# A change to a kernel

A Trainium2 kernel in raw Bass. Each change is traced through the code before it is run; then its result is given, and at the end why.

## The inputs

From the reference program:

~~~python
D_MODEL = 1024
BATCH = 1
SEQ = 256
DEPTH = 2
CHUNK = 64
N_MIXERS = 3
ALPHA = (2.0 * DEPTH) ** 0.25
BETA = (8.0 * DEPTH) ** -0.25
LN_EPS = 1e-5
RMS_EPS = 1e-6
SC_WIDTH = 3
MLA_HEADS = 8
QK_NOPE = 128
QK_ROPE = 64
V_HEAD = 128
Q_LORA = 3 * D_MODEL // 8
KV_LORA = D_MODEL // 4
ROPE_THETA = 10000.0
Q_BLOCK = 128
CONF_WIDTH = 31
D_FF = 4 * D_MODEL
N_A = len(range(0, DEPTH, N_MIXERS))
N_B = len(range(1, DEPTH, N_MIXERS))
N_C = len(range(2, DEPTH, N_MIXERS))
N_A_LAYERS = DEPTH // 2
N_B_LAYERS = DEPTH - N_A_LAYERS
EPS = 1e-6
D_RNN = D_MODEL
RG_HEADS = 4
RG_BLOCK = D_RNN // RG_HEADS
CONV_W = 4
RG_C = 8.0
HEAD_DIM = 128
N_HEADS = D_MODEL // HEAD_DIM
D_ATT = N_HEADS * HEAD_DIM
MOBA_BLOCK = 256
MOBA_TOPK = 3
Q_CHUNK = 16
NEG_INF = -1e30
_drawn_inputs = setup_inputs
def setup_inputs(seed=0):
    out = dict(first_inputs(seed))
    for name, value in second_inputs(seed + 1).items():
        if name != "x":
            out[name + "_2"] = value
    return out
def setup_inputs(seed=0):
    import zlib
    import numpy as np
    out = dict(_drawn_inputs(seed))
    spreads = {}
    factors = {'mla_g_q': 8.0,
     'mla_g_kv': 8.0,
     'mla_w_uk': 2.856,
     'norm_g_2': 8.0,
     'rg_conv_b_2': 7.553,
     'rg_b_a_2': 8.0,
     'rg_b_x_2': 8.0,
     'kv_norm_g_2': 8.0,
     'kv_mod_b_2': 8.0,
     'final_norm_g_2': 2.82}
    for name, (base, spread) in spreads.items():
        noise = np.random.default_rng([zlib.crc32(name.encode()), seed]).standard_normal(out[name].shape)
        drawn = base * np.exp(spread * noise) if base else spread * noise
        out[name] = jnp.asarray(drawn.astype(out[name].dtype))
    for name, factor in factors.items():
        out[name] = (out[name] * factor).astype(out[name].dtype)
    return out
~~~

## The kernel

This version passes the check below. Parts that the changes do not touch are left out, as marked.

~~~python
from contextlib import ExitStack
import concourse.bass as bass
import numpy as np
from concourse import mybir
F32 = mybir.dt.float32
F32R = mybir.dt.float32r
ALU = mybir.AluOpType
ACT = mybir.ActivationFunctionType
AXX = mybir.AxisListType.X
P = 128
SEQ, D, D_FF = 256, 1024, 4096
TB = SEQ // P
KT = D // P
# ... lines 14 to 16 left out
QT, CT = Q_LORA // P, KV_LORA // P
RG_C = 8.0
ALPHA = 4.0 ** 0.25
LN_EPS, RMS_EPS = 1e-5, 1e-6
NEG_INF = -1e30
GT = 2
FFG = D_FF // (GT * P)
MXG = D // (GT * P)
SCMODS = 2
NMOD = 2 * FFG
PIECE = 2048
RAW = 3
RING = 6
# ... lines 30 to 33 left out
FILL = 3
GROUPS = {"sc": MXG, "ff0": FFG, "mla": MXG, "ff1": FFG, "rg": MXG, "mo": MXG}
# ... lines 36 to 38 left out
    def add(phase, kind, n, cols=PIECE):
# ... lines 40 to 88 left out
    return phase in ("ff0", "ff1") and (kind == "up" and g >= 2 or kind == "down" and g == FFG - 1)
# ... lines 90 to 100 left out
def unit_table():
# ... lines 102 to 118 left out
    t.extend([("mla", "k", 0), ("mla", "k", 1), ("mla", "tq", 1), ("mla", "kpe"), ("mla", "k", 2), ("mla", "k", 3)])
    attention("mla", ("qn", "qp"))
    t.extend(("ff1", g) for g in range(FFG))
    t.extend([("gate", 0, 0), ("rg", "u", 0), ("rg", "u", 1), ("gate", 0, 1)])
    t.extend(("rg", kind, g) for g in range(MXG) for kind in "axg")
    t.extend(("mo", "v", b, n) for b in range(TB) for n in range(2))
    t.extend(("mo", "k", g) for g in range(MXG))
    attention("mo", "qg")
# ... lines 127 to 132 stand in the diff
def down_table():
    t = []
    for phase, groups in GROUPS.items():
        t.extend((phase, g, b) for g in range(groups - TAIL[phase]) for b in range(TB))
        t.extend((phase, g, b) for b in range(TB) for g in range(groups - TAIL[phase], groups))
    return t
DN = {key: n for n, key in enumerate(down_table())}
def last_unit(phase, kind, n):
    if kind == "up":
        return (phase, n)
    if phase == "mla" and kind == "q":
        return ("mla", "qp", n)
# ... lines 145 to 151 stand in the diff
    "relu": {"ff0": FFG, "ff1": FFG},
    "hidden_high": HIDDEN,
    "hidden_low": {p: n - FILL * (p in ("ff0", "ff1")) for p, n in HIDDEN.items()},
    "token_hidden": {"ff0": FILL, "ff1": FILL},
    "turned": {"ff0": FILL, "ff1": FILL},
# ... lines 157 to 163 stand in the diff
    "staged_0": {p: TB for p in SCALED},
    "staged_1": {p: TB for p in SCALED},
    "queries_staged": {"rs2": TB},
    "queries_high": {"rs2": 2 * TB + 1},
    "queries_low": {"rs2": 2 * TB + 1},
# ... lines 169 to 173 left out
def nth(signal, phase, i=0):
    count = 0
    if signal == "rstd_ready":
        phase, i = {"ln3": ("ln3", 2 * i), "rs1": ("ln3", 2 * i + 1)}.get(phase, (phase, i))
    for p, n in SIGNALS[signal].items():
        if p == phase:
            return count + i + 1
        count += n
    raise KeyError((signal, phase))
# ... lines 183 to 192 left out
def build(nc, weights, x_in, cols_in, consts_in, rows_in, out):
    with ExitStack() as ctx:
        def sb(name, shape, dt=F32):
            return ctx.enter_context(nc.sbuf_tensor(name, shape, dt))
        raw = sb("raw", [P, RAW, PIECE])
        w_high = sb("w_high", [P, RING, PIECE], F32R)
        w_low = sb("w_low", [P, RING, PIECE], F32R)
        x = sb("x", [P, TB, D])
        z = sb("z", [P, TB, D])
        xT_h = sb("xT_h", [P, KT, SEQ], F32R)
        xT_l = sb("xT_l", [P, KT, SEQ], F32R)
        stage = sb("stage", [P, 2, 512])
        rows = sb("rows", [P, 2, D])
        consts = sb("consts", [P, 2 * P + 2 * SEQ])
        ones = sb("ones", [P, P])
        cols = sb("cols", [P, NCOL])
        modcol = sb("modcol", [P, 2 * NMOD])
        buf_a = sb("buf_a", [P, 2, 512])
        buf_b = sb("buf_b", [P, 2, 512])
        hT_h = sb("hT_h", [P, HRING * GT, SEQ], F32R)
# ... lines 213 to 219 stand in the diff
        kT_f, area_f = flat(kT), flat(area)
        c_row, c_half = kT_f[:, 1024:], area_f[:, 1024:]
        stats = small[:, 0:48].rearrange("p (b n) -> p b n", b=2 * TB)
        mv = small[:, 48:56].rearrange("p (b n) -> p b n", b=2 * TB)
        ve = small[:, 56:60]
        rstd = small[:, 60:64]
# ... lines 226 to 231 stand in the diff
        def col(name, n=0):
            return cols[:, COL[name] + n:COL[name] + n + 1]
        def colrange(name, n=KT, start=0):
            return cols[:, COL[name] + start:COL[name] + start + n]
        def mcol(name, n):
# ... lines 237 to 239 left out
        Y = [[ctx.enter_context(nc.psum_tensor(f"Y{b}{h}", [P, 512], F32)) for h in range(2)] for b in range(TB)]
        bank = [ctx.enter_context(nc.psum_tensor(f"bank{n}", [P, 512], F32)) for n in range(PBANKS)]
        modulation = {"rs1": (lambda kt: A0[:, kt:kt + 1], lambda kt: mcol("shift0", kt)),
                      "rs2kv": (lambda kt: AK[:, kt:kt + 1], lambda kt: mcol("kv_shift", kt)),
                      "rs2": (lambda kt: A1[:, kt:kt + 1], lambda kt: mcol("shift1", kt))}
        def tok(b):
            return slice(b * P, (b + 1) * P)
        def sem(name):
            return ctx.enter_context(nc.semaphore(name))
        raw_in = [sem(f"raw_in{n}") for n in range(RAW)]
        half_high, half_low = sem("half_high"), sem("half_low")
        w_high_ready = sem("w_high_ready")
        raw_done = sem("raw_done")
        product = sem("product")
        transposed = sem("transposed")
        summed = sem("summed")
        evacuated = [sem(f"evacuated{n}") for n in range(PBANKS)]
        latent = sem("latent")
        c_in, c_tanh, mod_ready = sem("c_in"), sem("c_tanh"), sem("mod_ready")
        S = {name: sem(name) for name in SIGNALS}
        relu, hidden_high, hidden_low = S["relu"], S["hidden_high"], S["hidden_low"]
        x_in_done = [sem(f"x_in_done{b}") for b in range(TB)]
        part_in = [sem(f"part_in{n}") for n in range(3)]
        ident_in_done, consts_in_done, cols_in_done = sem("ident_in_done"), sem("consts_in_done"), sem("cols_in_done")
        gain_in, shift_in, key_turn_in = sem("gain_in"), sem("shift_in"), sem("key_turn_in")
        ones_ready, lam_exp_in, lam_exp = sem("ones_ready"), sem("lam_exp_in"), sem("lam_exp")
        prm_ready, diag_ready = sem("prm_ready"), sem("diag_ready")
        kpe_ready, lora_ready, lora_high, lora_low, rope_ready = sem("kpe_ready"), sem("lora_ready"), sem("lora_high"), sem("lora_low"), sem("rope_ready")
        u_ready, conv_ready, uc_high, uc_low = sem("u_ready"), sem("conv_ready"), sem("uc_high"), sem("uc_low")
        gate_tanh, decay_ready, ratio_ready, root_ready = sem("gate_tanh"), sem("decay_ready"), sem("ratio_ready"), sem("root_ready")
# ... lines 270 to 275 stand in the diff
        def await_product(eng, *key):
            eng.wait_ge(product, UN[key] + 1)
        def u_bank(g):
            return Y[g // 2][g % 2]
        def await_evacuated(eng, *key):
            eng.wait_ge(evacuated[UN[key] % PBANKS], UN[key] // PBANKS + 1)
        def evacuates(*key):
# ... lines 283 to 285 left out
        def await_piece_used(eng, n):
            phase, kind, i = PIECES[n][0]
            if kind == "down":
                eng.wait_ge(summed, DN[phase, i, TB - 1] + 1)
# ... lines 290 to 315 left out
        def _(sp):
            def load_row(slot, which, semaphore):
                sp.dma_start(rows[:, slot, :], rows_in[which, :].partition_broadcast(P)).then_inc(semaphore, 16)
            for b in range(TB):
                sp.dma_start(x[:, b, :], x_in[b * P:(b + 1) * P, :]).then_inc(x_in_done[b], 16)
                if b == 0:
                    sp.dma_start(ident, consts_in[:, 0:P]).then_inc(ident_in_done, 16)
            half = PIECE // 2
            first, second = (weights[n * P * PIECE:(n + 1) * P * PIECE].rearrange("(p n) -> p n", p=P) for n in range(2))
            sp.dma_start(raw[:, 0, 0:512], first[:, 0:512]).then_inc(part_in[0], 16)
            sp.dma_start(raw[:, 0, 512:half], first[:, 512:half]).then_inc(part_in[1], 16)
            sp.dma_start(raw[:, 0, half:], first[:, half:]).then_inc(raw_in[0], 16)
            sp.dma_start(raw[:, 1, 0:half], second[:, 0:half]).then_inc(part_in[2], 16)
            sp.dma_start(raw[:, 1, half:], second[:, half:]).then_inc(raw_in[1], 16)
            start = 0
            for s, (kind, n) in enumerate(STREAM):
                if s >= RAW:
                    sp.wait_ge(raw_done, s - RAW + 1)
                src = weights[start:start + P * WIDTH[s]].rearrange("(p n) -> p n", p=P)
                if s >= 2:
                    sp.dma_start(raw[:, s % RAW, 0:WIDTH[s]], src).then_inc(raw_in[s % RAW], 16)
                start += P * WIDTH[s]
                if s == 2:
                    sp.dma_start(cols[:, :], cols_in).then_inc(cols_in_done, 16)
                    sp.dma_start(c_row, rows_in[9, :].partition_broadcast(P)).then_inc(c_in, 16)
                if s == RAW:
                    sp.dma_start(consts[:, P:], consts_in[:, P:2 * P + 2 * SEQ]).then_inc(consts_in_done, 16)
                key = PIECES[n][0] if kind == "w" else None
                which = {("sc", "down", 0): 0, ("ff0", "up", 8): 1, ("ff1", "up", 0): 2, ("ff1", "up", 8): 3}.get(key)
                if key == ("mla", "uk", 0):
                    await_evacuated(sp, "ff0", FFG - 1)
                    sp.dma_start(buf_a[:, 1, 2 * P:], consts_in[:, 2 * P + 2 * SEQ:]).then_inc(key_turn_in, 16)
                if which is not None:
                    if which in (1, 3):
                        sp.wait_ge(S["x_ready"], nth("x_ready", f"ln{which - 1}", 2 * TB - 1))
                    if which == 2:
                        await_product(sp, "mla", "S", HEADS - 1)
                        sp.dma_start(c_row, rows_in[9, :].partition_broadcast(P)).then_inc(c_in, 16)
                    load_row(0, 2 * which, gain_in)
# ... lines 355 to 365 stand in the diff
            mm = nc.tensor.matmul
            issued = [0, 0]
            def open_unit(*key):
                u = UN[key]
# ... lines 370 to 372 left out
            def in_order(*key):
                assert UN[key] == issued[0], (key, UNITS[issued[0]])
                issued[0] += 1
            def await_piece(n):
                pe.wait_ge(raw_done, AT["w", n] + 1)
            def await_xT(phase, b, q):
                pe.wait_ge(S["xT_low"], nth("xT_low", phase, 2 * b + q))
            def up_tile(dst, n, tile, kts, xh, xl, fresh=None):
                for kt in range(kts):
# ... lines 382 to 387 left out
                    high, low = w_high[:, n % RING, c:c + P], w_low[:, n % RING, c:c + P]
# ... lines 389 to 403 left out
            def up_block(dst, n, b, fresh, part=range(KT)):
                await_piece(n)
                o = dst[:, b * SEQ:(b + 1) * SEQ]
                high, low = (w[:, n % RING, :].rearrange("p (t k c) -> p t k c", t=GT, k=KT) for w in (w_high, w_low))
# ... lines 408 to 414 left out
            def turn(phase, g):
                pe.wait_ge(S["token_hidden"], nth("token_hidden", phase, g))
# ... lines 417 to 421 left out
            def token_major(dst, n, kts, width, c0, stride, b, xh, xl, first, final, fresh=None):
                for kt in range(kts):
                    if fresh and kt % 4 == 0:
                        await_xT(fresh, b, kt // 4)
                    c = kt * stride + c0
                    high, low = w_high[:, n % RING, c:c + width], w_low[:, n % RING, c:c + width]
                    mm(dst, xh[:, kt, tok(b)], high, start=first and kt == 0, stop=False)
                    mm(dst, xh[:, kt, tok(b)], low, start=False, stop=False)
                    last = mm(dst, xl[:, kt, tok(b)], high, start=False, stop=final and kt == kts - 1)
                return last
            def across(n, key, kts, width, c0=0, stride=None, xh=xT_h, xl=xT_l, blocks=range(TB)):
                dst = open_unit(*key)
                await_piece(n)
                for i, b in enumerate(blocks):
                    last = token_major(dst[:, i * width:(i + 1) * width], n, kts, width, c0, stride or width, b, xh, xl, True, True)
                in_order(*key)
                last.then_inc(product, 1)
            def down(phase, g, b, th=hT_h, tl=hT_l):
                assert DN[phase, g, b] == issued[1]
                issued[1] += 1
                n = PI[phase, "down", g]
                if th is hT_h:
                    t0 = hslot(phase, g)
                    if phase in ("ff0", "ff1") and g < FILL:
                        await_evacuated(pe, phase, g)
                    else:
                        pe.wait_ge(hidden_low, nth("hidden_low", phase, g - FILL * (phase in ("ff0", "ff1"))))
                else:
                    for h in (GT * g, GT * g + 1) if phase == "mla" else ():
                        await_evacuated(pe, phase, "O", h)
                    if phase == "mo":
                        pe.wait_ge(S["o_low"], nth("o_low", phase, GT * g + GT - 1))
                    th, tl, t0 = head_tiles(phase, GT * g)
                await_piece(n)
                for t in range(GT):
                    first, final = g == 0 and t == 0, g == GROUPS[phase] - 1 and t == GT - 1
                    high = [w_high[:, n % RING, t * D + h * 512:t * D + (h + 1) * 512] for h in range(2)]
                    low = [w_low[:, n % RING, t * D + h * 512:t * D + (h + 1) * 512] for h in range(2)]
                    for h in range(2):
                        mm(Y[b][h][:, :], th[:, t0 + t, tok(b)], high[h], start=first, stop=False)
                        mm(Y[b][h][:, :], th[:, t0 + t, tok(b)], low[h], start=False, stop=False)
                    for h in range(2):
                        last = mm(Y[b][h][:, :], tl[:, t0 + t, tok(b)], high[h], start=False, stop=final)
                last.then_inc(summed, 1)
            def tail(phase, th=hT_h, tl=hT_l, early=None):
                for b in range(TB):
                    for g in range(GROUPS[phase] - TAIL[phase], GROUPS[phase]):
                        if early and b and g == GROUPS[phase] - 1:
                            early()
                        down(phase, g, b, th, tl)
            def transposes(name, src, signal=None, blocks=range(TB), z_name=None):
                for b in blocks:
                    for q in range(2):
                        if signal:
                            pe.wait_ge(S[signal], nth(signal, name, 2 * b + q))
                        if z_name:
                            pe.wait_ge(S["z_ready"], nth("z_ready", z_name, 2 * b + q))
                        for i in range(4):
                            kt = 4 * q + i
                            last = nc.tensor.transpose(Y[b][q][:, i * P:(i + 1) * P], src[:, b, kt * P:(kt + 1) * P], ident)
                        last.then_inc(transposed, 1)
            def feed_forward(phase, fresh, early=None):
                first = [open_unit(phase, g) for g in range(FILL)]
# ... lines 485 to 488 left out
                for g in range(FILL):
                    in_order(phase, g)
                    up_block(first[g], PI[phase, "up", g], 1, fresh).then_inc(product, 1)
# ... lines 492 to 500 left out
            def gate_row(layer, n):
# ... lines 502 to 505 left out
                mm(dst[:, :], ones[:, :], diag[:, n * 512:(n + 1) * 512], start=True, stop=True).then_inc(product, 1)
# ... lines 507 to 522 left out
            def values(phase, heads, between=lambda: None):
                v = z if phase == "mla" else area_v
                for h in heads:
                    dst = open_unit(phase, "PT", h)
                    pe.wait_ge(S["probs"], nth("probs", phase, TB * h + 1))
# ... lines 528 to 534 left out
                for h in heads:
# ... lines 536 to 540 left out
                    mm(dst[:, P:SEQ], v[:, 1, h * P:(h + 1) * P], pT[:, SEQ:SEQ + P], start=False, stop=True).then_inc(product, 1)
# ... lines 542 to 658 left out
            up_block(inputs[0], PI["rg", "u", 0], 1, "rs1").then_inc(product, 1)
# ... lines 660 to 662 left out
            up_block(inputs[1], PI["rg", "u", 1], 1, "rs1", quarter[1]).then_inc(product, 1)
# ... lines 664 to 702 left out
            def project_moba(g):
                for kind in "qg":
                    n, dst = PI["mo", kind, g], open_unit("mo", kind, g)
                    await_piece(n)
                    for tile in range(GT):
                        for kt in range(KT):
# ... lines 709 to 712 left out
                            high, low = w_high[:, n % RING, c:c + P], w_low[:, n % RING, c:c + P]
                            mm(o, high, xh[:, kt, :], start=kt == 0, stop=False)
                            mm(o, high, xl[:, kt, :], start=False, stop=False)
                            last = mm(o, low, xh[:, kt, :], start=False, stop=kt == KT - 1)
                    in_order("mo", kind, g)
                    last.then_inc(product, 1)
            def await_q_moba(g):
                await_evacuated(pe, "mo", "q", g)
                if g == 0:
                    for b, n in ((0, 1), (1, 0), (1, 1)):
                        await_evacuated(pe, "mo", "v", b, n)
# ... lines 724 to 740 stand in the diff
        @block.gpsimd
        def _(pool):
            chain = [0]
            def link(instruction):
                chain[0] += 1
                instruction.then_inc(pool_chain, 1)
                pool.wait_ge(pool_chain, chain[0])
            nc.gpsimd.memset(ones[:, :], 1.0).then_inc(ones_ready, 1)
            link(nc.gpsimd.memset(minus_half, -0.5))
            def roots(*names, blocks=range(TB)):
                for b, name in [(b, name) for b in blocks for name in names]:
                    if name in SQUARES:
                        pool.wait_ge(S["squares"], nth("squares", name, 2 * b + 1))
                        link(nc.gpsimd.tensor_scalar(ve[:, b:b + 1], ssum[:, 2 * b:2 * b + 1], ssum[:, 2 * b + 1:2 * b + 2],
                                                     RMS_EPS * D, ALU.add, ALU.add))
                        nc.gpsimd.tensor_tensor(rstd[:, b:b + 1], ve[:, b:b + 1], minus_half[:, 0:1], ALU.pow)\
                            .then_inc(S["rstd_ready"], 1)
                    else:
                        pool.wait_ge(S["var_ready"], nth("var_ready", name, b))
                        root(slice(b, b + 1), mv[:, b, 1:2], LN_EPS)
            def root(n, src, epsilon):
                link(nc.gpsimd.tensor_scalar(ve[:, n], src, 1.0, epsilon, ALU.mult, ALU.add))
                nc.gpsimd.tensor_tensor(rstd[:, n], ve[:, n], minus_half[:, 0:n.stop - n.start], ALU.pow)\
                    .then_inc(S["rstd_ready"], 1)
# ... lines 765 to 771 left out
            roots("ln0")
            roots("ln1")
            for b in range(TB):
                for i in range(2):
                    n = TB * i + b
                    pool.wait_ge(S["var_ready"], nth("var_ready", "latent", 2 * b + i))
                    root(slice(n, n + 1), msq[:, n:n + 1], RMS_EPS)
            roots("ln2")
            roots("ln3", "rs1", blocks=[0])
            pool.wait_ge(mod_ready, 1)
            diagonals(0, 0)
            roots("ln3", blocks=[1])
            diagonals(0, 1)
            roots("rs1", blocks=[1])
            roots("rs2")
# ... lines 787 to 796 stand in the diff
            def split_ahead(key, ahead=AHEAD):
                while done[0] < len(PIECES) and done[0] <= PI[key] + ahead:
                    n = done[0]
                    s = AT["w", n]
                    if n == 1:
                        part_high(2, 1, 0, PIECE // 2)
                    act.wait_ge(raw_in[s % RAW], 16 * (s // RAW + 1))
                    if n >= RING:
                        await_piece_used(act, n - RING)
                    start = PIECE // 2 if n <= 1 else 0
                    nc.scalar.copy(w_high[:, n % RING, start:COLS[n]], raw[:, s % RAW, start:COLS[n]]).then_inc(w_high_ready, 1)
                    done[0] += 1
            def hidden_high_of(phase, g):
# ... lines 810 to 812 left out
                elif g >= back:
                    act.wait_ge(summed, DN[phase, g - back, TB - 1] + 1)
                t0 = hslot(phase, g)
                src = buf_b[:, g % 2, :].rearrange("p (t s) -> p t s", t=GT)
                nc.scalar.copy(hT_h[:, t0:t0 + GT, :], src).then_inc(hidden_high, 1)
            def turned_high(phase, g):
                act.wait_ge(S["turned"], nth("turned", phase, g))
                src = bank_of(phase, g)[:, :].rearrange("p (t s) -> p t s", t=GT)
                nc.scalar.copy(hT_h[:, hslot(phase, g):hslot(phase, g) + GT, :], src).then_inc(hidden_high, 1)
            def norm_transposed(name, blocks=range(TB)):
                for b in blocks:
                    for q in range(2):
                        await_transposed(act, name, b, q)
                        src = Y[b][q][:, :].rearrange("p (t s) -> p t s", t=4)
                        nc.scalar.copy(xT_h[:, 4 * q:4 * q + 4, tok(b)], src).then_inc(S["xT_high"], 1)
            def rms_squares(name, source, b):
                for h in range(2):
                    cut = slice(h * 512, (h + 1) * 512)
                    act.wait_ge(S["x_ready"], nth("x_ready", source, 2 * b + h))
                    squared = rows[:, 0, cut] if (name, b) == ("rs3", 0) else z[:, b, cut]
                    nc.scalar.activation(squared, x[:, b, cut], ACT.Square, accum_out=ssum[:, 2 * b + h:2 * b + h + 1])\
                        .then_inc(S["squares"], 1)
            def rms_scale(name, b):
                act.wait_ge(S["rstd_ready"], nth("rstd_ready", name, b))
                for h in range(2):
                    cut = slice(h * 512, (h + 1) * 512)
                    nc.scalar.mul(z[:, b, cut], x[:, b, cut], rstd[:, b:b + 1]).then_inc(S["z_ready"], 1)
            def scaled_transposed(name, b, gain, shift, between=lambda: None):
# ... lines 841 to 848 left out
                for q in range(2):
                    act.wait_ge(S[f"staged_{q}"], nth(f"staged_{q}", name, b))
# ... lines 851 to 854 left out
            def scaled_alone(name, b, gain, shift):
                for q in range(2):
# ... lines 857 to 861 left out
                    act.wait_ge(S[f"staged_{q}"], nth(f"staged_{q}", name, b))
                    nc.scalar.copy(xT_h[:, 4 * q:4 * q + 4, tok(b)], stage[:, q, :].rearrange("p (t s) -> p t s", t=4))\
                        .then_inc(S["xT_high"], 1)
            def queries_high(b):
                gain, shift = modulation["rs2"]
                act.wait_ge(S["xT_low"], nth("xT_low", "rs2kv", 2 * TB - 1))
# ... lines 868 to 872 left out
                nc.scalar.copy(hT_h[:, 0:4, tok(b)], stage[:, b, :].rearrange("p (t s) -> p t s", t=4)).then_inc(S["queries_high"], 1)
                act.wait_ge(S["queries_staged"], b + 1)
                nc.scalar.copy(hT_h[:, 4:6, tok(b)], buf_a[:, b, 0:2 * P].rearrange("p (t s) -> p t s", t=2)).then_inc(S["queries_high"], 1)
            def feed_forward(phase):
                for g in range(FFG):
# ... lines 878 to 880 left out
                    if g >= 2:
                        if g - 2 < FILL:
                            act.wait_ge(S["token_hidden"], nth("token_hidden", phase, g - 2))
# ... lines 884 to 909 left out
            def outputs_high(phase, heads):
                for h in heads:
# ... lines 912 to 915 left out
                    th, _, t = head_tiles(phase, h)
# ... lines 917 to 951 left out
            def latent_high(kind, b):
                await_evacuated(act, "mla", kind, b)
                t0, kts, src = (QT, CT, buf_b[:, 1, b * CT * P:(b + 1) * CT * P]) if kind == "tkv" else (0, QT, stage[:, b, 0:QT * P])
# ... lines 955 to 1034 left out
            for i in range(MXG):
# ... lines 1036 to 1046 left out
                nc.scalar.activation(area_f[:, 1536:2048], stage[:, 0, :], ACT.Square).then_inc(square_ready, 1)
# ... lines 1048 to 1057 left out
                nc.scalar.activation(thg, bank_of("rg", "g", i)[:, :], ACT.Tanh, scale=0.5).then_inc(gate_tanh, 1)
# ... lines 1059 to 1088 left out
            for g in range(MXG + 1):
# ... lines 1090 to 1093 left out
                if g < MXG:
                    split_ahead(("mo", "q", g))
                    await_product(act, "mo", "q", g)
                    if g == 0:
                        act.wait_ge(S["x_ready"], nth("x_ready", "rg", 2 * TB - 1))
                    t0 = GT * (g % 2)
                    nc.scalar.mul(q_all[:, t0:t0 + GT, :], bank_of("mo", "q", g)[:, :].rearrange("p (t s) -> p t s", t=2),
# ... lines 1101 to 1105 left out
                    nc.scalar.activation(stage[:, :, SEQ:], bank_of("mo", "g", g)[:, :].rearrange("p (t s) -> p t s", t=2),
                                         ACT.Tanh, scale=0.5).then_inc(gate_tanh, 1)
                else:
                    for n in range(2):
                        await_product(act, "gate", 1, n)
                        nc.scalar.copy(z[:, 1, n * 512:(n + 1) * 512], bank_of("gate", 1, n)[:, :]).then_inc(evacuates("gate", 1, n), 1)
                if g:
                    transposed_high("mo", heads)
                    outputs_high("mo", heads)
# ... lines 1115 to 1122 stand in the diff
            chain = [0]
            done = [0]
            tt, ts, stt = nc.vector.tensor_tensor, nc.vector.tensor_scalar, nc.vector.scalar_tensor_tensor
            def link(instruction):
                chain[0] += 1
                instruction.then_inc(dve_chain, 1)
                dve.wait_ge(dve_chain, chain[0])
            def f32(ap):
                return ap.bitcast(F32)
            def part_low(part, n, a, b):
                dve.wait_ge(half_high, part + 1)
                tt(w_low[:, n, a:b], raw[:, n, a:b], f32(w_high[:, n, a:b]), ALU.subtract).then_inc(half_low, 1)
            def split_ahead(key, ahead=AHEAD, mods=0):
                stop = AT["w", min(PI[key] + ahead, len(PIECES) - 1)] + mods
                assert all(kind == "mod" for kind, _ in STREAM[stop - mods + 1:stop + 1])
                while done[0] <= stop:
# ... lines 1139 to 1148 left out
                    else:
                        dve.wait_ge(raw_in[s % RAW], 16 * (s // RAW + 1))
                        for t in range(2):
                            part = slot[:, t * D:(t + 1) * D]
                            last = stt(out=part, in0=part, scalar=0.5, in1=c_row, op0=ALU.mult, op1=ALU.mult,
                                       accum_out=modcol[:, 2 * n + t:2 * n + t + 1])
                        last.then_inc(raw_done, 1)
                    done[0] += 1
            def hidden_low_of(phase, g):
                dve.wait_ge(hidden_high, nth("hidden_high", phase, g))
                t0 = hslot(phase, g)
                src = buf_b[:, g % 2, :].rearrange("p (t s) -> p t s", t=GT)
                tt(hT_l[:, t0:t0 + GT, :], src, f32(hT_h[:, t0:t0 + GT, :]), ALU.subtract).then_inc(hidden_low, 1)
            def marked(instruction):
                chain[0] += 1
                instruction.then_inc(dve_chain, 1)
                return chain[0]
            def await_rstd(name, b):
                dve.wait_ge(S["rstd_ready"], nth("rstd_ready", name, b))
            def turned_low(phase, g):
                dve.wait_ge(hidden_high, nth("hidden_high", phase, g))
                t0 = hslot(phase, g)
                src = bank_of(phase, g)[:, :].rearrange("p (t s) -> p t s", t=GT)
                tt(hT_l[:, t0:t0 + GT, :], src, f32(hT_h[:, t0:t0 + GT, :]), ALU.subtract).then_inc(evacuates(phase, g), 1)
            def layer_norm_sums(name, phase, b):
                dve.wait_ge(summed, DN[phase, GROUPS[phase] - 1, b] + 1)
                residual = [marked(stt(out=Y[b][h][:, :], in0=x[:, b, h * 512:(h + 1) * 512], scalar=ALPHA,
                                       in1=Y[b][h][:, :], op0=ALU.mult, op1=ALU.add)) for h in range(2)]
                for h in range(2):
                    dve.wait_ge(dve_chain, residual[h])
# ... lines 1179 to 1181 left out
                dve.wait_ge(S["var_ready"], nth("var_ready", name, b))
            def layer_norm_apply(name, b, between=lambda: None):
                n = int(name[2])
                dve.wait_ge(gain_in, 16 * (n + 1))
                centred = [marked(stt(out=Y[b][h][:, :], in0=Y[b][h][:, :], scalar=mv[:, b, 0:1],
                                      in1=rows[:, 0, h * 512:(h + 1) * 512], op0=ALU.subtract, op1=ALU.mult)) for h in range(2)]
                dve.wait_ge(shift_in, 16 * (n + 1))
                between()
                await_rstd(name, b)
                for h in range(2):
                    dve.wait_ge(dve_chain, centred[h])
                    stt(out=x[:, b, h * 512:(h + 1) * 512], in0=Y[b][h][:, :], scalar=rstd[:, b:b + 1],
                        in1=rows[:, 1, h * 512:(h + 1) * 512], op0=ALU.mult, op1=ALU.add).then_inc(S["x_ready"], 1)
            def gated_residual(phase, layer, b):
# ... lines 1196 to 1215 stand in the diff
                   f32(xT_h[:, 4 * q:4 * q + 4, tok(b)]), ALU.subtract).then_inc(S["xT_low"], 1)
            def split_transposed(name, b, gain, shift):
                await_transposed(dve, name, b, 1)
                for i in range(4):
                    last = ts(stage[:, 1, i * P:(i + 1) * P], Y[b][1][:, i * P:(i + 1) * P], gain(4 + i), shift(4 + i),
# ... lines 1221 to 1224 left out
                dve.wait_ge(S["xT_low"], nth("xT_low", name, 2 * b + 1))
            def low_transposed(name, b):
                for q in range(2):
                    dve.wait_ge(S["xT_high"], nth("xT_high", name, 2 * b + q))
                    tt(xT_l[:, 4 * q:4 * q + 4, tok(b)], Y[b][q][:, :].rearrange("p (t s) -> p t s", t=4),
                       f32(xT_h[:, 4 * q:4 * q + 4, tok(b)]), ALU.subtract).then_inc(S["xT_low"], 1)
            def modulation_parameters():
                tt(modcol[:, :], modcol[:, :], colrange("mod_b", 2 * NMOD), ALU.add).then_inc(mod_ready, 1)
# ... lines 1233 to 1236 left out
                ts(prm[:, 0:3, :], prm[:, 0:3, :], float(D) ** 0.5, None, ALU.mult).then_inc(prm_ready, 1)
# ... lines 1238 to 1252 left out
            def feed_forward(phase):
                for g in range(FFG):
                    if g == 0 or g >= FILL:
                        split_ahead((phase, "up", g), AHEAD if g else AHEAD - 1)
                    dve.wait_ge(relu, nth("relu", phase, g))
                    if 2 <= g < FILL + 2:
                        dve.wait_ge(S["turned"], nth("turned", phase, g - 2))
# ... lines 1260 to 1270 left out
            def softmax(phase, heads):
# ... lines 1272 to 1281 left out
                for h in heads:
# ... lines 1283 to 1285 left out
                    for b in range(TB):
                        p = buf_a[:, h % 2, b * SEQ:b * SEQ + (b + 1) * P]
                        ts(p, p, rinv[:, c + b:c + b + 1], None, ALU.mult).then_inc(S["probs"], 1)
            def outputs_low(phase, heads):
# ... lines 1290 to 1293 left out
                for h in heads:
                    th, tl, t = head_tiles(phase, h)
                    dve.wait_ge(S["o_high"], nth("o_high", phase, h))
# ... lines 1297 to 1299 left out
                    else:
                        tt(tl[:, t, :], stage[:, h % 2, 0:SEQ], f32(th[:, t, :]), ALU.subtract).then_inc(S["o_low"], 1)
# ... lines 1302 to 1372 left out
            def latent_gained(i, b):
                kts, gain, unit = (QT, "g_q", ("mla", "tq", b)) if i else (CT, "g_kv", ("mla", "tkv", b))
# ... lines 1375 to 1379 left out
            def latent_low(i, b):
                dve.wait_ge(lora_high, 2 * b + i + 1)
                t0, kts, src = (0, QT, stage[:, b, 0:QT * P]) if i else (QT, CT, buf_b[:, 1, b * CT * P:(b + 1) * CT * P])
# ... lines 1383 to 1467 left out
            def convolved_low(g):
                dve.wait_ge(uc_high, g + 1)
                tt(hT_l[:, 4:6, :], kT[:, 2 * (g % 2):2 * (g % 2) + 2, :], f32(hT_h[:, 4:6, :]), ALU.subtract).then_inc(uc_low, 1)
# ... lines 1471 to 1475 left out
            for i in range(MXG):
# ... lines 1477 to 1485 left out
                stt(out=ratio, in0=area_f[:, 1536:2048], scalar=1.0, in1=th_l, op0=ALU.add, op1=ALU.mult).then_inc(ratio_ready, 1)
# ... lines 1487 to 1489 left out
                stt(out=th_x, in0=th_x, scalar=1.0, in1=uc, op0=ALU.add, op1=ALU.mult).then_inc(gated_ready, 1)
# ... lines 1491 to 1503 left out
                stt(out=buf_b[:, i % 2, :], in0=hs, scalar=0.5, in1=sg, op0=ALU.mult, op1=ALU.mult).then_inc(rg_hidden, 1)
# ... lines 1505 to 1534 left out
            tt(xT_l[:, 6:8, :].rearrange("p t (b s) -> p t b s", b=TB), buf_a[:, :, 2 * P:].rearrange("p b (t s) -> p t b s", t=2),
               f32(xT_h[:, 6:8, :]).rearrange("p t (b s) -> p t b s", b=TB), ALU.subtract).then_inc(S["queries_low"], 1)
            for g in range(MXG + 1):
# ... lines 1538 to 1540 left out
                if g < MXG:
                    split_ahead(("mo", "q", g))
                    split_ahead(("mo", "g", g))
                    dve.wait_ge(gate_tanh, MXG + g + 1)
                    t0 = 2 * GT + GT * (g % 2)
                    stt(out=q_all[:, t0:t0 + GT, :], in0=stage[:, :, SEQ:], scalar=1.0,
                        in1=bank_of("mo", "g", g)[:, :].rearrange("p (t s) -> p t s", t=2),
                        op0=ALU.add, op1=ALU.mult).then_inc(evacuates("mo", "g", g), 1)
# ... lines 1549 to 1563 stand in the diff
    return w.reshape(kts, P, n // width, width).transpose(1, 2, 0, 3).reshape(P, -1)
def k_major(w, kts):
    return w.reshape(kts, P, w.shape[1]).transpose(1, 0, 2).reshape(P, -1)
def piece_of(i, phase, kind, g):
    sl = slice(g * GT * P, (g + 1) * GT * P)
# ... lines 1569 to 1572 left out
    if phase == "sc":
        return tiles(i["sc_w_in"][0][:, "BCh".index(kind) * D:][:, sl], KT)
# ... lines 1575 to 1627 left out
def kernel(**inputs):
# ... lines 1629 to 1631 left out
    rows = np.stack([i["ln_mix_g"][0], i["ln_mix_b"][0], i["ln_ff_g"][0], i["ln_ff_b"][0],
# ... lines 1633 to 1641 left out
~~~

## The check

Each version is built for the chip and then run in the instruction-level simulator with its race detector on. The run must end, and the outputs must be finite and agree with the reference within bounds. A version can fail by a data race, a semaphore race, a deadlock, NaN or inf, wrong values, a read of memory that it has not written, or a refusal by the build. The simulator fills memory that was never written with NaN and refuses most reads of bytes that still belong to an earlier tile.

## Change 1, to the kernel above

~~~diff
--- before.py
+++ after.py
@@ -127,6 +127,7 @@
     return t
 UNITS = unit_table()
 UN = {key: n for n, key in enumerate(UNITS)}
+LAST = [(0, 512), (512, 768), (768, 1024)]
 NORMS = ("init", "ln0", "ln1", "ln2", "rs1", "rs2kv")
 TR = {key: n for n, key in enumerate((name, b, q) for name in NORMS for b in range(TB) for q in range(2))}
 SCALED = ("rs1", "rs2kv")
@@ -145,7 +146,7 @@
     return {"uk": ("mla", "k", 3), "uv": ("mla", "v", 1, 1),
             "ax": ("rg", "x", n), "v": ("mo", "v", TB - 1, n // 2)}.get(kind, (phase, kind, n))
 LAYER_NORMS = {"ln0": TB, "ln1": TB, "latent": 2 * TB, "ln2": TB, "ln3": TB}
-SQUARES = {"rs1": 2 * TB, "rs2": 2 * TB, "rs3": 2 * TB}
+SQUARES = {"rs1": 2 * TB, "rs2": 2 * TB, "rs3": TB + len(LAST)}
 ROOTS = {"ln0": TB, "ln1": TB, "latent": 2 * TB, "ln2": TB, "ln3": 2 * TB, "rs2": TB, "rs3": TB}
 HIDDEN = {"sc": MXG, "ff0": FFG, "ff1": FFG, "rg": MXG}
 SIGNALS = {
@@ -157,7 +158,7 @@
     "var_ready": LAYER_NORMS,
     "squares": SQUARES,
     "rstd_ready": ROOTS,
-    "x_ready": {"ln0": 2 * TB, "ln1": 2 * TB, "ln2": 2 * TB, "ln3": 2 * TB, "rg": 2 * TB, "mo": 2 * TB},
+    "x_ready": {"ln0": 2 * TB, "ln1": 2 * TB, "ln2": 2 * TB, "ln3": 2 * TB, "rg": 2 * TB, "mo": TB + len(LAST)},
     "z_ready": {"rs1": 2 * TB, "rs2": 2 * TB},
     "xT_high": {p: 2 * TB for p in NORMS},
     "xT_low": {p: 2 * TB for p in NORMS},
@@ -213,7 +214,7 @@
         hT_l = sb("hT_l", [P, HRING * GT, SEQ], F32R)
         kT = sb("kT", [P, KT, SEQ])
         area = sb("area", [P, KT, SEQ])
-        small = sb("small", [P, 87])
+        small = sb("small", [P, 121])
         ident, tri = consts[:, 0:P], consts[:, P:2 * P]
         cosT, sinT = consts[:, 2 * P:2 * P + SEQ], consts[:, 2 * P + SEQ:]
         flat = lambda t: t[:, :, :].rearrange("p a b -> p (a b)")
@@ -226,6 +227,7 @@
         minus_half = small[:, 77:79]
         msq = small[:, 79:83]
         ssum = small[:, 83:87]
+        last_sums, touch = small[:, 87:89], small[:, 89:121].rearrange("p (n k) -> p n k", n=2)
         nmx, rsum, rinv = (small[:, 65 + 4 * n:69 + 4 * n] for n in range(3))
         prm = sb("prm", [P, 12, KT])
         A0, A1, AK, HBA, HBX, C4 = (prm[:, n, :] for n in range(6))
@@ -270,6 +272,8 @@
         square_ready, rg_hidden = sem("square_ready"), sem("rg_hidden")
         gated_ready, scan_ready = sem("gated_ready"), sem("scan_ready")
         dve_chain, pool_chain = sem("dve_chain"), sem("pool_chain")
+        touched, gained = sem("touched"), sem("gained")
+        last_scaled = [sem(f"last_scaled{h}") for h in range(2)]
         last_half, final_gain, out_ready, out_done = sem("last_half"), sem("final_gain"), sem("out_ready"), sem("out_done")
         def bank_of(*key):
             return bank[UN[key] % PBANKS]
@@ -355,11 +359,15 @@
                     load_row(1, 2 * which + 1, shift_in)
             await_evacuated(sp, "mo", "O", HEADS - 1)
             load_row(1, 8, shift_in)
-            for b in range(TB):
-                for h in range(2):
-                    cut = slice(h * 512, (h + 1) * 512)
-                    sp.wait_ge(out_ready, 2 * b + h + 1)
-                    sp.dma_start(out[b * P:(b + 1) * P, cut], x[:, b, cut]).then_inc(out_done, 16)
+            for h in range(2):
+                cut = slice(h * 512, (h + 1) * 512)
+                sp.wait_ge(out_ready, h + 1)
+                sp.dma_start(out[0:P, cut], x[:, 0, cut]).then_inc(out_done, 16)
+            for h in range(2):
+                cut = slice(h * 512, (h + 1) * 512)
+                sp.wait_ge(last_scaled[h], 1)
+                sp.dma_start(out[P:2 * P, cut], x[:, 1, cut]).then_inc(out_done, 16)
+            sp.wait_ge(touched, 16 * 2)
             sp.wait_ge(out_done, 16 * 2 * TB)
         @block.tensor
         def _(pe):
@@ -724,17 +732,17 @@
             attention("mo", project_moba, await_q_moba, lambda: [gate_row(1, n) for n in range(2)])
             for g in range(1, MXG):
                 down("mo", g, 0, xT_h, xT_l)
-            for h in range(2):
+            for c0, c1 in LAST:
+                dst = Y[1][c0 // 512][:, c0 % 512:c0 % 512 + c1 - c0]
                 for g in range(1, MXG):
                     n = PI["mo", "down", g]
                     th, tl, t0 = head_tiles("mo", GT * g)
                     for t in range(GT):
-                        c = t * D + h * 512
-                        high, low = w_high[:, n % RING, c:c + 512], w_low[:, n % RING, c:c + 512]
-                        final = g == MXG - 1 and t == GT - 1
-                        mm(Y[1][h][:, :], th[:, t0 + t, tok(1)], high, start=False, stop=False)
-                        mm(Y[1][h][:, :], th[:, t0 + t, tok(1)], low, start=False, stop=False)
-                        last = mm(Y[1][h][:, :], tl[:, t0 + t, tok(1)], high, start=False, stop=final)
+                        high, low = (w[:, n % RING, t * D + c0:t * D + c1] for w in (w_high, w_low))
+                        final = c1 % 512 == 0 and g == MXG - 1 and t == GT - 1
+                        mm(dst, th[:, t0 + t, tok(1)], high, start=False, stop=False)
+                        mm(dst, th[:, t0 + t, tok(1)], low, start=False, stop=False)
+                        last = mm(dst, tl[:, t0 + t, tok(1)], high, start=False, stop=final)
                 last.then_inc(last_half, 1)
             issued[1] += MXG - 1
             assert issued == [len(UNITS), len(DN)]
@@ -787,10 +795,17 @@
             await_transposed(pool, "rs2kv", TB - 1, 1)
             for n in range(2):
                 diagonals(1, n)
-            roots("rs3")
+            roots("rs3", blocks=[0])
+            pool.wait_ge(S["squares"], nth("squares", "rs3", 3))
+            link(nc.gpsimd.tensor_scalar(last_sums[:, 0:1], ssum[:, 2:3], ssum[:, 3:4], RMS_EPS * D, ALU.add, ALU.add))
+            pool.wait_ge(S["squares"], nth("squares", "rs3", 4))
+            link(nc.gpsimd.tensor_scalar(ve[:, 1:2], last_sums[:, 1:2], last_sums[:, 0:1], 0.0, ALU.add, ALU.add))
+            nc.gpsimd.tensor_tensor(rstd[:, 1:2], ve[:, 1:2], minus_half[:, 0:1], ALU.pow).then_inc(S["rstd_ready"], 1)
         @block.scalar
         def _(act):
             done = [0]
+            act.dma_start(touch[:, 0, :], weights[0:P * PIECE].rearrange("(p n) -> p n", p=P)[:, 0:16]).then_inc(touched, 16)
+            act.dma_start(touch[:, 1, :], x_in[P:2 * P, 0:16]).then_inc(touched, 16)
             def part_high(part, n, a, b):
                 act.wait_ge(part_in[part], 16)
                 nc.scalar.copy(w_high[:, n, a:b], raw[:, n, a:b]).then_inc(half_high, 1)
@@ -1115,8 +1130,16 @@
             split_ahead(("mo", "down", 0))
             act.wait_ge(shift_in, 16 * 5)
             nc.scalar.mul(rows[:, 1, :], rows[:, 1, :], float(D) ** 0.5).then_inc(final_gain, 1)
-            for b in range(TB):
-                rms_squares("rs3", "mo", b)
+            rms_squares("rs3", "mo", 0)
+            for i, (c0, c1) in enumerate(LAST):
+                act.wait_ge(S["x_ready"], nth("x_ready", "mo", TB + i))
+                nc.scalar.activation(rows[:, 0, c0:c1], x[:, 1, c0:c1], ACT.Square,
+                                     accum_out=ssum[:, 2 + i:3 + i] if i < 2 else last_sums[:, 1:2]).then_inc(S["squares"], 1)
+            act.wait_ge(S["rstd_ready"], nth("rstd_ready", "rs3", 1))
+            for c0, c1 in LAST[1:]:
+                act.wait_ge(gained, 2 if c0 == 512 else 3)
+                last = nc.scalar.mul(x[:, 1, c0:c1], z[:, 0, c0:c1], rstd[:, 1:2])
+            last.then_inc(last_scaled[1], 1)
             assert done[0] == len(PIECES)
         @block.vector
         def _(dve):
@@ -1196,20 +1219,15 @@
                 if b == 0:
                     for n in range(2):
                         await_evacuated(dve, "gate", layer, n)
-                by_column = (phase, b) == ("mo", 1)
-                if not by_column:
-                    dve.wait_ge(summed, DN[phase, GROUPS[phase] - 1, b] + 1)
+                dve.wait_ge(summed, DN[phase, GROUPS[phase] - 1, b] + 1)
                 gate = rows[:, 0, :] if layer == 0 else z[:, 1, :]
                 gated = []
                 for h in range(2):
-                    if by_column:
-                        dve.wait_ge(last_half, h + 1)
                     gated.append(marked(tt(Y[b][h][:, :], Y[b][h][:, :], gate[:, h * 512:(h + 1) * 512], ALU.mult)))
-                    if by_column or h:
-                        for i in [h] if by_column else range(2):
-                            cut = slice(i * 512, (i + 1) * 512)
-                            dve.wait_ge(dve_chain, gated[i])
-                            tt(x[:, b, cut], x[:, b, cut], Y[b][i][:, :], ALU.add).then_inc(S["x_ready"], 1)
+                for h in range(2):
+                    cut = slice(h * 512, (h + 1) * 512)
+                    dve.wait_ge(dve_chain, gated[h])
+                    tt(x[:, b, cut], x[:, b, cut], Y[b][h][:, :], ALU.add).then_inc(S["x_ready"], 1)
             def staged_low(name, b, q):
                 dve.wait_ge(S["xT_high"], nth("xT_high", name, 2 * b + q))
                 tt(xT_l[:, 4 * q:4 * q + 4, tok(b)], stage[:, q, :].rearrange("p (t s) -> p t s", t=4),
@@ -1549,15 +1567,32 @@
                 if g:
                     outputs_low("mo", heads)
             split_ahead(("mo", "down", 0))
-            for b in range(TB):
-                gated_residual("mo", 1, b)
-                if b == 0:
-                    dve.wait_ge(final_gain, 1)
-                await_rstd("rs3", b)
-                for h in range(2):
-                    cut = slice(h * 512, (h + 1) * 512)
-                    stt(out=x[:, b, cut], in0=x[:, b, cut], scalar=rstd[:, b:b + 1], in1=rows[:, 1, cut], op0=ALU.mult, op1=ALU.mult)\
-                        .then_inc(out_ready, 1)
+            gated_residual("mo", 1, 0)
+            dve.wait_ge(final_gain, 1)
+            await_rstd("rs3", 0)
+            for h in range(2):
+                cut = slice(h * 512, (h + 1) * 512)
+                stt(out=x[:, 0, cut], in0=x[:, 0, cut], scalar=rstd[:, 0:1], in1=rows[:, 1, cut], op0=ALU.mult, op1=ALU.mult)\
+                    .then_inc(out_ready, 1)
+            def gate_taken(i):
+                c0, c1 = LAST[i]
+                dst = Y[1][c0 // 512][:, c0 % 512:c0 % 512 + c1 - c0]
+                dve.wait_ge(last_half, i + 1)
+                link(tt(dst, dst, z[:, 1, c0:c1], ALU.mult))
+                tt(x[:, 1, c0:c1], x[:, 1, c0:c1], dst, ALU.add).then_inc(S["x_ready"], 1)
+            def gain_taken(i):
+                c0, c1 = LAST[i]
+                dve.wait_ge(S["x_ready"], nth("x_ready", "mo", TB + i))
+                tt(z[:, 0, c0:c1], x[:, 1, c0:c1], rows[:, 1, c0:c1], ALU.mult).then_inc(gained, 1)
+            gate_taken(0)
+            gain_taken(0)
+            for i in (1, 2):
+                gate_taken(i)
+            for i in (1, 2):
+                gain_taken(i)
+            await_rstd("rs3", 1)
+            dve.wait_ge(gained, 1)
+            ts(x[:, 1, 0:512], z[:, 0, 0:512], rstd[:, 1:2], None, ALU.mult).then_inc(last_scaled[0], 1)
             assert done[0] == len(STREAM)
 def tiles(w, kts, width=P):
     k, n = w.shape
~~~

### Trace

1. Hunks in order.
- `LAST`: three column ranges, (0,512), (512,768), (768,1024).
- `SQUARES["rs3"]` and `x_ready["mo"]` grow from 4 to 5.
- `small` grows from 87 to 121 columns; new views `last_sums` (87:89) and `touch` (89:121, shape [P,2,16]).
- New semaphores `touched`, `gained`, `last_scaled[0..1]`.
- SP: block 1 is stored after `last_scaled[h]`; final wait on `touched` 32.
- PE: the block 1 tail runs in three column groups into `Y[1][0]` and `Y[1][1]`, each incrementing `last_half`.
- Pool: the rs3 root for block 1 is formed from three partial sums.
- ACT: two DMAs into `touch`; three squares into `rows[:, 0]`; two muls into `x[:, 1, 512:]`.
- DVE: `by_column` leaves `gated_residual`; new `gate_taken`, `gain_taken`, and a final `ts`.

2. PE loop by hand.
- Trip (0,512): `dst = Y[1][0][:, 0:512]`, `final` true on the last tile, `last_half` becomes 1.
- Trip (512,768): `dst = Y[1][1][:, 0:256]`; 768 % 512 = 256, so `final` is never true; `last_half` becomes 2.
- Trip (768,1024): `dst = Y[1][1][:, 256:512]`, `final` true at the end, `last_half` becomes 3.
- MXG = 1024/(2·128) = 4, so each trip issues 3 groups × 2 tiles × 3 = 18 matmuls.
- Weight columns run `t * D + c0` to `t * D + c1`, at most 2048 = PIECE.
- All have `start=False`, so they add onto the g = 0 partial sum from `down("mo", 0, 1)`, whose call is left out. The Trainium skill, "PSUM — Partial Sum Buffer", states that the last-in-group flag does nothing on hardware, so the missing `stop` on trip 2 leaves the sums right.

3. Does DVE touch a bank that PE is still writing? A [128,512] fp32 PSUM tensor is 2 KiB per partition, one bank, so `Y[1][1]` is a single bank.
- `gate_taken(0)` waits `last_half` ≥ 1 and works on `Y[1][0]`, while PE has moved to `Y[1][1]`. The banks differ and trip 1 has completed.
- `gate_taken(1)` has `dve.wait_ge(last_half, i + 1)`, value 2. It then runs `tt(dst, dst, z[:, 1, c0:c1], ALU.mult)`, which reads and writes `Y[1][1][:, 0:256]`, and `tt(x[:, 1, c0:c1], x[:, 1, c0:c1], dst, ALU.add)`, which reads it again.
- PE goes from `last.then_inc(last_half, 1)` of trip 2 straight into trip 3. The loop body holds no `wait_ge`, so 18 matmuls write `Y[1][1][:, 256:512]` on all 128 partitions.
- Every wait DVE has passed by then (among them `last_half` 1 and 2, `x_ready`, `dve_chain`, `summed`, `final_gain`, `rstd_ready` for block 0) depends on nothing in trip 3. PE in turn waits for nothing from DVE.
- The Trainium skill, "PSUM — Partial Sum Buffer", states that two engines on the same bank and quadrant collide even when their columns are disjoint, and that guarding must go by bank. Here the bank and all four quadrants are shared.
- In the earlier code DVE waited `last_half` ≥ h+1 for a whole bank and PE never returned to it. The split removes that property for bank `Y[1][1]`.
Finding: an unordered PE write against a DVE read and write in one PSUM bank.

4. Semaphore counts.
- `x_ready["mo"]`: `gated_residual("mo", 1, 0)` gives 2, three `gate_taken` give 3, total 5. Indices `TB + i` = 2, 3, 4 name the third to fifth increments. All come from DVE.
- `squares["rs3"]`: 2 from `rms_squares`, 3 from the new loop. Pool index 1 covers block 0, index 3 covers `ssum[:, 2:4]`, index 4 covers `last_sums[:, 1:2]`.
- `rstd_ready["rs3"]` stays 2: one from `roots`, one from the new pow.
- `gained` reaches 3; ACT waits 2 then 3, DVE waits 1.
- `out_ready` reaches 2, `out_done` 64, `touched` 32 with a single wait for the full count.
Each wait has a reachable value from one producer.

5. Is there a cycle? DVE `await_rstd("rs3", 1)` needs Pool, which needs squares 3 and 4, which need `x_ready` from `gate_taken`, all earlier on DVE. ACT's waits on `gained` follow its squares, and `gain_taken(1)` and `gain_taken(2)` sit before DVE's `await_rstd`. The chain runs forward only.

6. New ACT writes to `rows[:, 0, c0:c1]`. Block 0 squares write the same bytes just before (`squared = rows[:, 0, cut]`). The first new square waits for `x_ready` index 2. DVE increments that after `await_rstd("rs3", 0)`, which follows Pool's wait on squares index 1. So both block 0 squares have completed first. The three new ranges are disjoint. `ssum[:, 2:4]` was last read by Pool in rs2, earlier in Pool's chain than the rs3 block 0 root, so the same path orders it.

7. Writes to `z[:, 0, c0:c1]` in `gain_taken`. The earlier code also wrote `z[:, 1]` squares here, so `z` is free as scratch late on; for `z[:, 0]` the printed earlier users are `rms_scale` and the PE transposes, which precede the PE tail that `last_half` follows. Other users in left-out lines cannot be traced. Reads: DVE `ts` follows `gained` ≥ 1, ACT muls follow `gained` 2 and 3. The gain `rows[:, 1]` is covered by `dve.wait_ge(final_gain, 1)`.

8. Final writes to `x[:, 1]`. DVE's `ts` overwrites 0:512 after `rstd_ready`, hence after all squares, and after `gained` ≥ 1. ACT's muls overwrite 512:768 and 768:1024 after the same root and the matching `gained`. The store of 512:1024 waits `last_scaled[1]`, attached to the second mul only. The ACT queue is stated to be strict FIFO; completion of the first mul rests on that, and this point lies later than step 3 in any case.

9. Pool arithmetic. `last_sums[:, 0:1]` = ssum2 + ssum3 + eps·D, linked; `ve[:, 1:2]` = last_sums1 + last_sums0 + 0, linked; then pow −0.5. Output is x · gain·√D · rstd, equal to the earlier formula. `ve[:, 1:2]` was last used in rs2, before the linked block 0 step. Both `last_sums` columns are written before their reads.

10. `touch` DMAs. Issued from ACT, fp32 to fp32, [128,16] each, destination columns 89:105 and 105:121, inside 121 and never read. Sources are inputs. SBUF growth is 34 × 4 = 136 bytes, and four semaphores are added; neither total can be formed from the printed lines.

11. Weighing. Counts, cycles, values and SBUF ordering close. The fault that stands is step 3: `gate_taken(1)` is released at `last_half` = 2 while trip 3 writes the other half of bank `Y[1][1]`, with no order in either direction on any schedule. The remaining doubt is whether the detector tracks this pair by bank or only by bytes, and the check lists a PSUM bank conflict as a race. The forecast is a data race on `Y[1][1]`.

Verdict before the run: it fails with a data race (chance of passing: 14 in 100).

### Result

The version failed with a data race.

~~~text
PsumBankConflict: PSUM bank conflict (core 0): DVE READ(Y11) and the earlier PE WRITE(Y11) both use PSUM bank 3, partitions 0-31, and nothing orders them: the earlier instruction is PE instruction #5123 and engine DVE is only synchronized with PE instructions through #5105.
Prior Instruction I-6134 :  PE Matmult out=[dt.float32@Y11_set+256:[[512, 128], [1, 256]]] in=[dt.float32r@w_high_set+5888:[[12288, 128], [1, 256]], dt.float32r@hT_l_set+384:[[1536, 128], [1, 128]]] start_tensor_calc=False stop_tensor_calc=True tile_size=(128, 128) tile_position=(0, 0)  update:S[last_half]++1
Current Instruction I-8667 : DVE TensorTensor wait:S[last_half]>=2 out=[dt.float32@Y11_set:[[512, 128], [1, 256]]] in=[dt.float32@Y11_set:[[512, 128], [1, 256]], dt.float32@z_set+1536:[[2048, 128], [1, 256]]] op=AluOpType.mult  update:S[dve_chain]++1
~~~

## Trying a fix

Step 3 found this: DVE #I-8667, released at `last_half` 2, reads `Y11` columns 0:256 while PE #5123 writes from column 256 of bank 3. `gate_taken` must wait until the whole bank is finished, count 3 for both later ranges; range 0 has its own bank.

~~~diff
--- before.py
+++ after.py
@@ -1578,5 +1578,5 @@
                 c0, c1 = LAST[i]
                 dst = Y[1][c0 // 512][:, c0 % 512:c0 % 512 + c1 - c0]
-                dve.wait_ge(last_half, i + 1)
+                dve.wait_ge(last_half, len(LAST) if i else 1)
                 link(tt(dst, dst, z[:, 1, c0:c1], ALU.mult))
                 tt(x[:, 1, c0:c1], x[:, 1, c0:c1], dst, ALU.add).then_inc(S["x_ready"], 1)
~~~

Count 3 comes from the last matmul into `Y[1][1]`, so both later gatings follow every PE write there. PE waits for nothing from DVE in that loop, so no cycle appears, and no count or space changes. The three ranges still feed squares and scaling piece by piece. What remains is a fault that the first one hid, perhaps an earlier user of `z[:, 0]` in a left-out line or the missing `stop` of the second range. Both seem less likely than a pass. Chance of passing: 86 in 100.

The patched version passed the check.

The run confirms the cure in the simulator, not on a chip, where the patched version was not run: both ranges in `Y[1][1]` are now gated after PE has finished that bank. The patch gives up the overlap of `gate_taken(1)` with the third trip; the second `last_half` increment no longer releases work by itself. The piecewise squares, the gain and the scaling stay. The missing `stop` and `z[:, 0]` raised no complaint.

## Why change 1 failed

The rule comes from the Trainium skill, "PSUM — Partial Sum Buffer": two engines on one bank and quadrant must be ordered, even on disjoint columns. The earlier kernel was protected because each `last_half` increment closed a whole bank.

A chip would be harmed whenever the accesses overlap in time: that page reports a collision error and wrong or dropped data (not run).

The trace in hindsight. Step 3 decided it, and its 18 matmuls match #5123 − #5105. The message settles step 11's doubt: the detector tracks by bank. Step 11's "the check lists a PSUM bank conflict as a race" is false: the check names data races and does not mention PSUM banks. Only the result shows that such a conflict is counted as a data race.

Step 7 is false twice, without effect on the outcome. "`z` is free as scratch late on": `z[:, 1]` holds the gate that `gate_taken` reads. "the printed earlier users are `rms_scale` and the PE transposes": `rms_squares` also writes `z[:, 0]` for rs1 and rs2, and `values` takes `z` as `v` for mla.

Steps 2 and 7 rested on left-out lines. The run of the patched version showed no second fault. Step 8's reliance on the ACT queue's order for the single `last_scaled[1]` increment is the same in the patched version, and the simulator accepted it.

To carry over. When a matmul output is split into column ranges that are each handed to another engine by their own semaphore count, map every range to its PSUM bank. Check that every matmul after the awaited increment that writes the bank and quadrant that the consumer touches is ordered after the consumer's access. The same check applies to any two of the tensor, vector and scalar engines on one bank and quadrant.
